# A change to a kernel

A Trainium2 kernel in Tile for eight cores. Each change is traced through the code before it is run; then its result is given, and at the end why.

## The inputs

From the reference program:

~~~python
D_MODEL = 1024
BATCH = 1
SEQ = 256
DEPTH = 1
CHUNK = 64
HEAD_DIM = 64
FOX_HEADS = 8
HGRN_HEADS = 8
FOX_WIDTH = FOX_HEADS * HEAD_DIM
HGRN_WIDTH = HGRN_HEADS * HEAD_DIM
N_BRANCHES = 2
Q_BLOCK = 128
N_EXPERTS = 16
N_GROUPS = 4
EXPERTS_PER_GROUP = N_EXPERTS // N_GROUPS
TOP_K = 2
D_EXPERT = D_MODEL
MOE_BLOCK = 512
LN_EPS = 1e-5
RMS_EPS = 1e-6
MASK_VALUE = -1e30
ALPHA = (2 * DEPTH) ** 0.25
BETA = (8 * DEPTH) ** -0.25
IN_SIZES = (FOX_WIDTH, FOX_WIDTH, FOX_WIDTH, FOX_HEADS, HGRN_WIDTH, HGRN_WIDTH, HGRN_WIDTH, HGRN_WIDTH, N_BRANCHES * D_MODEL)
N_IN = sum(IN_SIZES)
VALUE_SLOTS = (2, 6)
FOX_F_SLOT = 3
kernel_name = 'hybrid_fox_hgrn2_grouped_moe_deepnorm'
_drawn_inputs = setup_float32
def setup_float32(seed: int = 0) -> dict:
    key = jax.random.key(0)
    ks = jax.random.split(key, 24)
    nrm = jax.random.normal
    f32 = jnp.float32
    col_scale = jnp.concatenate([jnp.full((s,), BETA if i in VALUE_SLOTS else 1.0, f32) for i, s in enumerate(IN_SIZES)])
    fox_f_off = sum(IN_SIZES[:FOX_F_SLOT])
    b_in = 0.02 * nrm(ks[4], (DEPTH, N_IN), f32)
    b_in = b_in.at[:, fox_f_off:fox_f_off + FOX_HEADS].add(jnp.linspace(1.0, 4.0, FOX_HEADS))
    return {
        'x': nrm(ks[0], (BATCH, SEQ, D_MODEL), f32),
        'ln_in_g': 1.0 + 0.02 * nrm(ks[1], (D_MODEL,), f32),
        'ln_in_b': 0.02 * nrm(ks[2], (D_MODEL,), f32),
        'w_in': nrm(ks[3], (DEPTH, D_MODEL, N_IN), f32) * D_MODEL ** -0.5 * col_scale,
        'b_in': b_in,
        'w_fox_branch': nrm(ks[5], (DEPTH, FOX_WIDTH, D_MODEL), f32) * FOX_WIDTH ** -0.5 * BETA,
        'hgrn_lb_logits': 0.1 * nrm(ks[6], (DEPTH, HGRN_WIDTH), f32),
        'hgrn_norm_g': 1.0 + 0.02 * nrm(ks[7], (DEPTH, HGRN_WIDTH), f32),
        'w_hgrn_branch': nrm(ks[8], (DEPTH, HGRN_WIDTH, D_MODEL), f32) * HGRN_WIDTH ** -0.5 * BETA,
        'w_mix_out': nrm(ks[9], (DEPTH, D_MODEL, D_MODEL), f32) * D_MODEL ** -0.5 * BETA,
        'b_mix_out': 0.02 * nrm(ks[10], (DEPTH, D_MODEL), f32),
        'ln1_g': 1.0 + 0.02 * nrm(ks[11], (DEPTH, D_MODEL), f32),
        'ln1_b': 0.02 * nrm(ks[12], (DEPTH, D_MODEL), f32),
        'router_w': nrm(ks[13], (D_MODEL, N_EXPERTS), f32) * D_MODEL ** -0.5,
        'router_b': 0.01 * nrm(ks[14], (N_EXPERTS,), f32),
        'expert_w1': nrm(ks[15], (DEPTH, N_EXPERTS, D_MODEL, D_EXPERT), f32) * D_MODEL ** -0.5,
        'expert_w3': nrm(ks[16], (DEPTH, N_EXPERTS, D_MODEL, D_EXPERT), f32) * D_MODEL ** -0.5 * BETA,
        'expert_w2': nrm(ks[17], (DEPTH, N_EXPERTS, D_EXPERT, D_MODEL), f32) * D_EXPERT ** -0.5 * BETA,
        'ln2_g': 1.0 + 0.02 * nrm(ks[18], (DEPTH, D_MODEL), f32),
        'ln2_b': 0.02 * nrm(ks[19], (DEPTH, D_MODEL), f32),
    }
def setup_float32(seed=0):
    import zlib
    import numpy as np
    out = dict(_drawn_inputs(seed))
    spreads = {}
    factors = {'hgrn_norm_g': 22.971,
     'ln2_g': 24.3,
     'ln2_b': 23.848,
     'b_mix_out': 2.724,
     'router_b': 2.692}
    for name, (base, spread) in spreads.items():
        noise = np.random.default_rng([zlib.crc32(name.encode()), seed]).standard_normal(out[name].shape)
        drawn = base * np.exp(spread * noise) if base else spread * noise
        out[name] = __import__('jax').numpy.asarray(drawn.astype(out[name].dtype))
    for name, factor in factors.items():
        out[name] = (out[name] * factor).astype(out[name].dtype)
    return out
def setup_inputs():
    return {k: jnp.asarray(v).astype(jnp.bfloat16) for k, v in setup_float32(0).items()}
~~~

## The kernel

This version passes the check below. Parts that the changes do not touch are left out, as marked.

~~~python
import ml_dtypes
import numpy as np
import concourse.bass as bass
from concourse import mybir
F32 = mybir.dt.float32
BF = mybir.dt.bfloat16
AF = mybir.ActivationFunctionType
OP = mybir.AluOpType
AX = mybir.AxisListType
GROUPS = [list(range(8))]
ALPHA = 2.0 ** 0.25
# ... lines 12 to 17 stand in the diff
    return {
        "w_fox_branch": (None, None, ALL8),
        "w_hgrn_branch": (None, None, ALL8),
        "hgrn_norm_g": (None, ALL8),
        "w_mix_out": (None, ALL8, None),
        "expert_w1": (None, ALL8, None, None),
        "expert_w3": (None, ALL8, None, None),
        "expert_w2": (None, ALL8, None, None),
    }
def _consts():
    i = np.arange(128)
    r, c = i[:, None], i[None, :]
    cols = {}
    cols["U"] = (r <= c)
    levels = []
    masks = []
    for j in range(7):
        m = 64 >> j
        ref = (i // (2 * m)) * 2 * m + m - 1
        right = i > ref
        M = np.zeros((128, 128))
        for t in range(128):
            if right[t]:
                M[ref[t] + 1 : t + 1, t] = 1
            else:
                M[t + 1 : ref[t] + 1, t] = 1
        levels.append(M)
        tr = i[right]
        masks.append(((r // (2 * m)) == (tr[None, :] // (2 * m))) & (~right[:, None]))
    seq = [
        ("U", r <= c),
        ("L4", levels[4]), ("L5", levels[5]), ("L6", levels[6]),
        ("M70", r > c),
        ("L0", levels[0]), ("L1", levels[1]), ("L2", levels[2]), ("L3", levels[3]),
        ("LM", np.concatenate(masks, 1)),
        ("SU", r < c),
        ("MASK", np.where(c > r, -1e30, 0.0)),
        ("B64", ((r // 64) == (c // 64)) / 64.0),
        ("TOK", ((r % 32) == (c % 32)) / 4.0),
        ("SEL", np.concatenate([((r % 16) == (np.arange(32)[None, :] - 16 * t)) for t in range(2)], 1)),
        ("IOTA", np.broadcast_to(np.arange(64)[None, :], (128, 64))),
    ]
    off, arrs, o = {}, [], 0
    for n, a in seq:
        off[n] = o
        arrs.append(np.asarray(a, dtype=np.float64))
        o += a.shape[1]
    C = np.concatenate(arrs, 1).astype(ml_dtypes.bfloat16)
    ident = np.concatenate([np.eye(128), (np.arange(128)[:, None] == np.arange(128)[None, :] // 32)], 1).astype(ml_dtypes.bfloat16)
    own = np.zeros((8, 128, 2, 32))
    for s in range(8):
        for t in range(2):
            for p in range(16):
                own[s, 16 * s + p, t, 16 * t + p] = 1
    return off, C, ident, own.reshape(8, 128, 64).astype(ml_dtypes.bfloat16)
def kernel(tc, ins, outs):
    nc = tc.nc
    out = outs[0]
    PS = bass.MemoryType.PSUM
    off, Cn, identn, ownn = _consts()
    c_dram = nc.inline_tensor(Cn, name="kconst")
    i_dram = nc.inline_tensor(identn, name="kident")
    o_dram = nc.inline_tensor(ownn, name="kown")
    NC = Cn.shape[1]
    V, S, T, G = nc.vector, nc.scalar, nc.tensor, nc.gpsimd
    with tc.tile_pool(name="sb", bufs=1) as sb, tc.tile_pool(name="ps", bufs=8, space=PS) as psp:
        def bank(name, dt=F32):
            return psp.tile([128, 512 if dt == F32 else 1024], dt, name=name, tag="b")
        spid = nc.sync.partition_id()
        vpid = nc.vector.partition_id()
        S.preload_act_table_set(LNEXP)
        x = ins["x"]
        xs = sb.tile([128, 2, 1024], BF, name="xs")
        nc.sync.dma_start(out=xs[:, 0, :], in_=x[0, 0:128, :])
        nc.scalar.dma_start(out=xs[:, 1, :], in_=x[0, 128:256, :])
        ident = sb.tile([128, 256], BF, name="ident")
        nc.scalar.dma_start(out=ident[:], in_=i_dram[:, :])
        lnrow = sb.tile([16, 128], BF, name="lnrow")
        G.dma_start(out=lnrow[0:8, :], in_=ins["ln_in_g"].rearrange("(a b) -> a b", b=128))
        G.dma_start(out=lnrow[8:16, :], in_=ins["ln_in_b"].rearrange("(a b) -> a b", b=128))
        vrow = sb.tile([4, 7, 256], BF, name="vrow")
        VN = ("ln_in_g", "ln_in_b", "b_mix_out", "ln1_g", "ln1_b", "ln2_g", "ln2_b")
        for i_, n in enumerate(VN):
            v = ins[n]
            v = (v if len(v.shape) == 1 else v[0]).rearrange("(q c) -> q c", q=4)
            G.dma_start(out=vrow[:, i_, :], in_=v)
        w_in = ins["w_in"]
        W = sb.tile([128, 8, 706], BF, name="W")
        bro = sb.tile([1, 706], BF, name="bro")
        b_in = ins["b_in"]
        V.memset(W[:, :, 193:194], 0.0)
        V.memset(bro[:, 193:194], 0.0)
        SEGS = ((2056, 2, 512, 64, 194), (1536, 1, 0, 1, 192), (1544, 2, 1536, 64, 322), (0, 3, 512, 64, 0), (3592, 2, 1024, 128, 450))
        def wload(base, nseg, step, n, dst):
            wv = w_in[0].rearrange("(k p) n -> p k n", p=128)
            for s in range(nseg):
                nc.sync.dma_start(
                    out=W[:, :, dst + s * n : dst + (s + 1) * n],
                    in_=wv[:, :, bass.ds(spid * n + (base + s * step), n)],
                )
        def bload(base, nseg, step, n, dst):
            for s in range(nseg):
                nc.sync.dma_start(
                    out=bro[:, dst + s * n : dst + (s + 1) * n],
                    in_=b_in[:, bass.ds(spid * n + (base + s * step), n)],
                )
        for a in SEGS[:4]:
            wload(*a)
        for a in SEGS[:4]:
            bload(*a)
        cst = sb.tile([128, NC], BF, name="cst")
        nc.sync.dma_start(out=cst[:], in_=c_dram[:, :])
        ngrow = sb.tile([1, 64], BF, name="ngrow")
        nc.sync.dma_start(out=ngrow[:], in_=ins["hgrn_norm_g"][:, :])
        wload(*SEGS[4])
        bload(*SEGS[4])
        own = sb.tile([128, 64], BF, name="own")
        nc.sync.dma_start(out=own[:], in_=o_dram[bass.ds(spid, 1), :, :].rearrange("o p f -> (o p) f"))
        WB = sb.tile([128, 8, 128], BF, name="WB")
        nc.sync.dma_start(out=WB[0:64], in_=ins["w_fox_branch"][0].rearrange("(r c) n -> c r n", c=64))
        nc.sync.dma_start(out=WB[64:128], in_=ins["w_hgrn_branch"][0].rearrange("(r c) n -> c r n", c=64))
        WM = sb.tile([128, 1024], BF, name="WM")
        nc.sync.dma_start(out=WM[:], in_=ins["w_mix_out"][0])
        RW = sb.tile([128, 8, 16], BF, name="RW")
        nc.sync.dma_start(out=RW[:], in_=ins["router_w"].rearrange("(k p) e -> p k e", p=128))
        rbrow = sb.tile([1, 16], BF, name="rbrow")
        nc.sync.dma_start(out=rbrow[:], in_=ins["router_b"].rearrange("(o e) -> o e", o=1))
        EW = {}
        chunks = []
        for nm, e in (("expert_w1", 0), ("expert_w3", 0), ("expert_w1", 1), ("expert_w3", 1), ("expert_w2", 0), ("expert_w2", 1)):
            tl = sb.tile([128, 8, 1024], BF, name=f"{nm}_{e}")
            src = ins[nm][0, e].rearrange("(k p) n -> p k n", p=128)
            for k in range(0, 8, 2):
                chunks.append(nc.sync.dma_start(out=tl[:, k : k + 2, :], in_=src[:, k : k + 2, :]))
# ... lines 152 to 166 stand in the diff
        V.memset(ones[:], 1.0)
        eps_ln = sb.tile([128, 1], F32, name="eps_ln")
        V.memset(eps_ln[:], LN_EPS)
        eps_rms = sb.tile([128, 1], F32, name="eps_rms")
        V.memset(eps_rms[:], RMS_EPS)
        one_c = sb.tile([128, 1], F32, name="one_c")
        V.memset(one_c[:], 1.0)
        tokc = sb.tile([128, 128], F32, name="tokc")
        V.tensor_copy(tokc[:], cc("TOK"))
# ... lines 176 to 183 stand in the diff
                V.bn_stats(out=st[:, j, :], in_=xs[:, t, 512 * j : 512 * j + 512])
            mv = sb.tile([128, 2], F32, name=f"mv{t}")
            V.bn_aggr(out=mv[:], in_=st[:].rearrange("p a b -> p (a b)"))
# ... lines 187 to 282 stand in the diff
                sl = slot(h, j)
                hp = slice(64 * h, 64 * h + 64)
                T.matmul(
                    PT[h][:, 64 * j : 64 * j + 64].rearrange("p (n m) -> p n m", m=m),
                    KD[hp, sl, :], right(QD[hp, sl, :], m), start=True, stop=True,
# ... lines 288 to 301 stand in the diff
            T.matmul(o, vH[:, h, :], AD[:, h, :], start=True, stop=False)
            if h == 1:
                T.matmul(o, vH[:, 0, :], AD[:, 2, :], start=False, stop=False)
            for j in range(7):
                m = 64 >> j
                T.matmul(
# ... lines 308 to 313 stand in the diff
        T.matmul(msp[:, 0:128], cc("B64"), sq[:], start=True, stop=True)
# ... lines 315 to 364 stand in the diff
                (r,) = c.sems
                tot = 0
                for d, s_ in zip(dst, src):
                    tot += c.remote_dma_broadcast_einops(d, s_, remote_sem=r, repeat=pat)
                c.wait_inc(r, tot, acquire=[d for d in dst])
        def alltoall(dst, src, pat):
            with tc.collective(replica_groups=GROUPS, shared_outs=[dst], sems=1) as c:
                (r,) = c.sems
                tot = c.remote_dma_broadcast_einops(dst, src, remote_sem=r, rearrange=pat)
                c.wait_inc(r, tot, acquire=[dst])
        allgather([oall[:]], [snd[:]], "R p f -> S p R f")
        gp = bank("gp")
        for gi in range(2):
            o = gp[:, 256 * gi : 256 * gi + 256]
            for k in range(8):
                T.matmul(o, W[:, k, 450 + 128 * gi : 578 + 128 * gi], xT[:, k, :], start=(k == 0), stop=False)
            T.matmul(o, bro[:, 450 + 128 * gi : 578 + 128 * gi], ones256[:], start=False, stop=True)
        gt = sb.tile([128, 512], F32, name="gt", tag="s_gt")
        V.tensor_scalar(gt[:], gp[:], -40.0, None, OP.max)
# ... lines 384 to 389 stand in the diff
                T.matmul(rp[32 * q : 32 * q + 32, 0:256], own[:, 32 * t : 32 * t + 32], xh[:, t, 256 * q : 256 * q + 256], start=(t == 0), stop=(t == 1))
        res = sb.tile([128, 256], F32, name="res")
        V.tensor_tensor(res[:], rp[:, 0:256], vecs["ln_in_g"], OP.mult)
        V.tensor_tensor(res[:], res[:], vecs["ln_in_b"], OP.add)
        V.scalar_tensor_tensor(res[:], res[:], ALPHA, vecs["b_mix_out"], OP.mult, OP.add)
        yF, yH = bank("yF"), bank("yH")
        for r in range(8):
            T.matmul(yF[:, 0:256], WB[0:64, r, :], oall[0:64, r, :], start=(r == 0), stop=(r == 7))
            T.matmul(yH[:, 0:256], WB[64:128, r, :], oall[64:128, r, :], start=(r == 0), stop=(r == 7))
        m1 = sb.tile([128, 256], F32, name="m1")
        m2 = sb.tile([128, 256], F32, name="m2")
        mx = sb.tile([128, 256], BF, name="mx")
        V.tensor_tensor(m1[:], yF[:, 0:256], gt[:, 0:256], OP.mult)
        V.tensor_tensor(m2[:], yH[:, 0:256], gt[:, 256:512], OP.mult)
        V.tensor_tensor(mx[:], m1[:], m2[:], OP.add)
        zs = sb.tile([128, 2, 1024], BF, name="zs")
        def evac(dst, src, i):
            if i % 2 == 0:
                V.tensor_copy(dst, src)
            else:
                S.activation(out=dst, in_=src, func=AF.Copy)
        for t in range(2):
            for n in range(2):
                zp = bank(f"zp{t}{n}")
                T.matmul(zp[:], mx[:, 128 * t : 128 * t + 128], WM[:, 512 * n : 512 * n + 512], start=True, stop=True)
                evac(zs[:, t, 512 * n : 512 * n + 512], zp[:], n)
        zr1 = sb.tile([128, 2, 1024], BF, name="zr1")
        alltoall(zr1[:].rearrange("p t f -> p (t f)"), zs[:].rearrange("p t f -> p (t f)"), "R (S p) f -> S (R p) f")
        def reduce_rows(src, name):
            p = bank(name)
            for q in range(4):
                for t in range(2):
                    T.matmul(p[32 * q : 32 * q + 32, 0:256], cst[:, off["SEL"] + 32 * t : off["SEL"] + 32 * t + 32], src[:, t, 256 * q : 256 * q + 256], start=(t == 0), stop=(t == 1))
            return p
        def layer_norm_rows(z, g, b, name):
            st = sb.tile([128, 6], F32, name=name + "_st")
            V.bn_stats(out=st[:], in_=z[:])
            mv = sb.tile([128, 2], F32, name=name + "_mv")
            V.bn_aggr(out=mv[:], in_=st[:])
            V.scalar_tensor_tensor(mv[:, 1:2], mv[:, 0:1], mv[:, 0:1], mv[:, 1:2], OP.mult, OP.add)
            sp = bank(name + "_sp")
            T.matmul(sp[:, 0:2], tokc[:], mv[:], start=True, stop=True)
            mt = sb.tile([128, 2], F32, name=name + "_mt")
            V.tensor_copy(mt[:], sp[:, 0:2])
            rv = sb.tile([128, 1], F32, name=name + "_rv")
            V.scalar_tensor_tensor(rv[:], mt[:, 0:1], mt[:, 0:1], mt[:, 1:2], OP.mult, OP.subtract)
            S.activation(out=rv[:], in_=rv[:], func=AF.Ln, bias=eps_ln[:], scale=-1.0)
            S.activation(out=rv[:], in_=rv[:], func=AF.Exp, scale=-0.5)
            u = sb.tile([128, 256], F32, name=name + "_u")
            V.scalar_tensor_tensor(u[:], z[:], mt[:, 0:1], g[:], OP.subtract, OP.mult)
            o = sb.tile([128, 256], BF, name=name + "_o")
            V.scalar_tensor_tensor(o[:], u[:], rv[:, 0:1], b, OP.mult, OP.add)
            return o
        z1p = reduce_rows(zr1, "z1p")
        z1 = sb.tile([128, 256], F32, name="z1")
        V.tensor_tensor(z1[:], z1p[:, 0:256], res[:], OP.add)
        x1 = layer_norm_rows(z1, vecs["ln1_g"], vecs["ln1_b"], "l1")
        XW = 1040
        X = sb.tile([32, XW], BF, name="X")
        for q in range(4):
            src, dst = x1[32 * q : 32 * q + 32, :], X[:, 256 * q : 256 * q + 256]
            if q % 2 == 0:
                G.tensor_copy(dst, src)
            else:
                S.activation(out=dst, in_=src, func=AF.Copy)
        xtp = bank("xtp", BF)
        for j in range(2):
            T.transpose(xtp[:, 128 * j : 128 * j + 128], x1[:, 128 * j : 128 * j + 128], ident[:, 0:128])
        x1T = sb.tile([128, 2, 128], BF, name="x1T")
        V.tensor_copy(x1T[:], xtp[:, 0:256].rearrange("p (j t) -> p j t", j=2))
        lgp = bank("lgp")
        for q in range(4):
            for j in range(2):
                T.matmul(lgp[0:32, 0:16], x1T[:, j, 32 * q : 32 * q + 32], RW[:, 2 * q + j, :], start=(q == 0 and j == 0), stop=False)
        T.matmul(lgp[0:32, 0:16], ones[0:1, 0:32], rbrow[:], start=False, stop=True)
        lg = sb.tile([32, 4, 4], F32, name="lg")
        V.tensor_copy(lg[:], lgp[0:32, 0:16].rearrange("p (g e) -> p g e", g=4))
        gm = sb.tile([32, 4], F32, name="gm")
        V.tensor_reduce(gm[:], lg[:], AX.X, OP.max)
        m1x = sb.tile([32, 1], F32, name="m1x")
        V.tensor_reduce(m1x[:], gm[:], AX.X, OP.max)
        V.tensor_scalar(gm[:], gm[:], m1x[:, 0:1], -1e30, OP.is_lt, OP.mult)
        V.tensor_tensor(lg[:], lg[:], gm[:].unsqueeze(2).broadcast_to([32, 4, 4]), OP.add)
# ... lines 473 to 475 left out
        V.tensor_scalar(nm1[:], m1x[:], -1.0, None, OP.mult)
        ew = sb.tile([32, 16], F32, name="ew")
        S.activation(out=ew[:], in_=lg[:].rearrange("p g e -> p (g e)"), func=AF.Exp, bias=nm1[:], scale=1.0)
        den = sb.tile([32, 1], F32, name="den")
        V.scalar_tensor_tensor(ew[:], lg[:].rearrange("p g e -> p (g e)"), t8[:, 1:2], ew[:], OP.is_ge, OP.mult, accum_out=den[:])
        V.reciprocal(den[:], den[:])
        V.tensor_scalar(X[:, 1024:1040], ew[:], den[:, 0:1], None, OP.mult)
        XA = sb.tile([128, 2, XW], BF, name="XA")
        allgather([XA[:, 0, :], XA[:, 1, :]], [X[0:16, :], X[16:32, :]], "R p f -> S (R p) f")
# ... lines 485 to 488 left out
        rkp = bank("rkp")
        T.matmul(rkp[:, 0:4], cc("SU"), mk[:].rearrange("p t e -> p (t e)"), start=True, stop=False)
        T.matmul(rkp[:, 2:4], ones[:], mk[:, 0, :], start=False, stop=True)
        rk = sb.tile([128, 4], F32, name="rk")
        V.scalar_tensor_tensor(rk[:], mk[:].rearrange("p t e -> p (t e)"), 1000.0, rkp[:, 0:4], OP.mult, OP.add)
        V.tensor_scalar(rk[:], rk[:], -1000.0, None, OP.add)
        P = sb.tile([128, 4, CAP], BF, name="P")
        V.tensor_tensor(P[:], cc("IOTA", 64).unsqueeze(1).broadcast_to([128, 4, CAP]), rk[:].unsqueeze(2).broadcast_to([128, 4, CAP]), OP.is_equal)
        PG = sb.tile([128, 4, CAP], BF, name="PG")
        V.tensor_tensor(PG[:], P[:], go[:].rearrange("p t e -> p (t e)").unsqueeze(2).broadcast_to([128, 4, CAP]), OP.mult)
        pgp = bank("pgp", BF)
        for t in range(2):
            T.transpose(pgp[:, 128 * t : 128 * t + 128], PG[:, 2 * t : 2 * t + 2, :].rearrange("p e s -> p (e s)"), ident[:, 0:128])
        PGT = sb.tile([128, 256], BF, name="PGT")
        V.tensor_copy(PGT[:], pgp[:, 0:256])
        xg = sb.tile([128, 8, 128], BF, name="xg", tag="s_D")
        for kg in range(2):
            xp = bank(f"xp{kg}")
            for k in range(4):
                kk = 4 * kg + k
                for t in range(2):
                    T.matmul(xp[:, 128 * k : 128 * k + 128], XA[:, t, 128 * kk : 128 * kk + 128], P[:, 2 * t : 2 * t + 2, :].rearrange("p e s -> p (e s)"), start=(t == 0), stop=(t == 1))
            evac(xg[:, 4 * kg : 4 * kg + 4, :], xp[:].rearrange("p (k s) -> p k s", k=4), kg)
        yp = [bank("yp0"), bank("yp1")]
        hTs = []
        for e in range(2):
            hp_ = {}
            for nm in ("expert_w1", "expert_w3"):
                hb = bank(f"h_{nm}_{e}")
                hp_[nm] = hb
                for m in range(8):
                    for k in range(8):
                        T.matmul(hb[:, CAP * m : CAP * m + CAP], EW[nm, e][:, k, 128 * m : 128 * m + 128], xg[:, k, CAP * e : CAP * e + CAP], start=(k == 0), stop=(k == 7))
            hs = sb.tile([128, 512], F32, name=f"hs{e}", tag="s_gt" if e == 0 else "hs1")
            S.activation(out=hs[:], in_=hp_["expert_w1"][:], func=AF.Silu)
            hT = sb.tile([128, 8, CAP], BF, name=f"hT{e}")
            V.tensor_tensor(hT[:].rearrange("p m s -> p (m s)"), hs[:], hp_["expert_w3"][:], OP.mult)
            hTs.append(hT)
# ... lines 527 to 534 left out
        for t in range(2):
            for n in range(2):
                sp = bank(f"sp{t}{n}")
# ... lines 538 to 540 left out
        alltoall(yr[:].rearrange("p t f -> p (t f)"), ys[:].rearrange("p t f -> p (t f)"), "R (S p) f -> S (R p) f")
        z2p = reduce_rows(yr, "z2p")
        z2 = sb.tile([128, 256], F32, name="z2")
        V.scalar_tensor_tensor(z2[:], x1[:], ALPHA, z2p[:, 0:256], OP.mult, OP.add)
        o2 = layer_norm_rows(z2, vecs["ln2_g"], vecs["ln2_b"], "l2")
        O = sb.tile([32, 1024], BF, name="O", tag="s_QD")
        for q in range(4):
            src, dst = o2[32 * q : 32 * q + 32, :], O[:, 256 * q : 256 * q + 256]
            if q % 2 == 0:
                V.tensor_copy(dst, src)
            else:
                S.activation(out=dst, in_=src, func=AF.Copy)
        OA = oall[:].rearrange("p (t a) f -> p t (a f)", t=2)
        allgather([OA[:, 0, :], OA[:, 1, :]], [O[0:16, :], O[16:32, :]], "R p f -> S (R p) f")
        for t in range(2):
            nc.sync.dma_start(out=out[0, 128 * t : 128 * t + 128, :], in_=OA[:, t, :])
~~~

## The check

Each version is built for the chip and then run in the instruction-level simulator with its race detector on. The run must end, and the outputs must be finite and agree with the reference within bounds. A version can fail by a data race, a semaphore race, a deadlock, NaN or inf, wrong values, a read of memory that it has not written, or a refusal by the build. The simulator fills memory that was never written with NaN and refuses most reads of bytes that still belong to an earlier tile. Tile gives a tile its slot at its first write; tiles of one tag take their slots in the order in which the code first writes them, while other ready work may be reordered; a deadlock over slots is found when the kernel is built. The race detector takes semaphore waits and drains, with what follows from them, as order. Queue order serves between TensorE's matmuls and transposes, except in the row-tile case below; on another engine it does not order a compute instruction's write after an earlier compute instruction's read, whatever the distance. It also counts as data races, when nothing orders them, two engines on one PSUM bank and 32-partition quadrant, reads included; two matmuls from different row tiles of one tiling mode into one bank and quadrant; and two Pool instructions in which different Q7 cores both read or both write the same 16 partitions, the cores being counted from each operand's start partition. A wait on an engine's compute instruction covers its earlier compute instructions. Most reads of SBUF or PSUM bytes last written under another tensor's name are refused, padding included.

## Change 1, to the kernel above

~~~diff
--- before.py
+++ after.py
@@ -12,6 +12,7 @@
 LN_EPS = 1e-5
 RMS_EPS = 1e-6
 CAP = 64
+LAG = 2
 LNEXP = "natural_log_exp_and_others"
 ALL8 = ("core_a", "core_b", "hbm")
 def input_shard_spec():
@@ -152,15 +153,8 @@
             EW[nm, e] = tl
         def gate_chunk(i, inst):
             tc.add_manual_dep(chunks[i].ins, inst.ins.name, mybir.DependencyInfo(mybir.DependencyClass.Sync, mybir.DependencyReason.DATA), reason="pace")
-        vecs = {}
-        for i_ in range(0, 7, 2):
-            n = min(2, 7 - i_)
-            vp = bank(f"vp{i_}")
-            T.matmul(vp[:, 0 : 256 * n], ident[0:4, 128:256], vrow[:, i_ : i_ + n, :], start=True, stop=True)
-            vt = sb.tile([128, n, 256], BF, name=f"vt{i_}")
-            S.activation(out=vt[:], in_=vp[:, 0 : 256 * n].rearrange("p (a b) -> p a b", a=n), func=AF.Copy)
-            for a in range(n):
-                vecs[VN[i_ + a]] = vt[:, a, :]
+        for i_ in range(LAG, 24):
+            gate_chunk(i_, chunks[i_ - LAG])
         def cc(name, n=128):
             return cst[:, off[name] : off[name] + n]
         ones = sb.tile([128, 128], BF, name="ones")
@@ -176,8 +170,9 @@
         lnp = bank("lnp", BF)
         T.transpose(lnp[:, 0:16], lnrow[:], ident[0:16, 0:16])
         lngb = sb.tile([128, 16], F32, name="lngb")
-        V.tensor_copy(lngb[:], lnp[:, 0:16])
         xh = sb.tile([128, 2, 1024], BF, name="xh")
+        pt = [bank(f"pt{kg}", BF) for kg in range(2)]
+        mvs = []
         for t in range(2):
             st = sb.tile([128, 2, 6], F32, name=f"st{t}")
             for j in range(2):
@@ -187,96 +182,129 @@
             rs = sb.tile([128, 1], F32, name=f"rs{t}")
             S.activation(out=rs[:], in_=mv[:, 1:2], func=AF.Ln, bias=eps_ln[:], scale=1.0)
             S.activation(out=rs[:], in_=rs[:], func=AF.Exp, scale=-0.5)
+            mvs.append((mv, rs))
             V.tensor_scalar(xh[:, t, :], xs[:, t, :], mv[:, 0:1], rs[:, 0:1], OP.subtract, OP.mult)
+            for kk in range(8):
+                kg, k = kk // 4, kk % 4
+                T.transpose(pt[kg][:, 256 * k + 128 * t : 256 * k + 128 * t + 128], xh[:, t, 128 * kk : 128 * kk + 128], ident[:, 0:128])
+        V.tensor_copy(lngb[:], lnp[:, 0:16])
         xT = sb.tile([128, 8, 256], BF, name="xT")
-        for kg in range(2):
-            pt = bank(f"pt{kg}", BF)
-            for k in range(4):
-                for t in range(2):
-                    kk = 4 * kg + k
-                    T.transpose(pt[:, 256 * k + 128 * t : 256 * k + 128 * t + 128], xh[:, t, 128 * kk : 128 * kk + 128], ident[:, 0:128])
-            for k in range(4):
-                kk = 4 * kg + k
-                src = pt[:, 256 * k : 256 * k + 256]
-                if k % 2 == 0:
-                    V.tensor_scalar(xT[:, kk, :], src, lngb[:, kk : kk + 1], lngb[:, 8 + kk : 9 + kk], OP.mult, OP.add)
-                else:
-                    S.activation(out=xT[:, kk, :], in_=src, func=AF.Identity, bias=lngb[:, 8 + kk : 9 + kk], scale=lngb[:, kk : kk + 1])
-        tokp = [bank(f"tokp{t}") for t in range(2)]
+        for kk in range(8):
+            kg, k = kk // 4, kk % 4
+            src = pt[kg][:, 256 * k : 256 * k + 256]
+            if kk % 2 == 0 or kk == 7:
+                V.tensor_scalar(xT[:, kk, :], src, lngb[:, kk : kk + 1], lngb[:, 8 + kk : 9 + kk], OP.mult, OP.add)
+            else:
+                S.activation(out=xT[:, kk, :], in_=src, func=AF.Identity, bias=lngb[:, 8 + kk : 9 + kk], scale=lngb[:, kk : kk + 1])
+        ones256 = sb.tile([1, 256], BF, name="ones256")
+        V.memset(ones256[:], 1.0)
+        tokp = bank("tokp")
+        tv = tokp[:, 0:388].rearrange("p (t n) -> p t n", t=2)
         for t in range(2):
             for k in range(8):
-                T.matmul(tokp[t][:, 0:194], xT[:, k, 128 * t : 128 * t + 128], W[:, k, 128:322], start=(k == 0), stop=False)
-            T.matmul(tokp[t][:, 0:194], ones[0:1, :], bro[:, 128:322], start=False, stop=True)
+                T.matmul(tv[:, t, :], xT[:, k, 128 * t : 128 * t + 128], W[:, k, 128:322], start=(k == 0), stop=False)
+            T.matmul(tv[:, t, :], ones[0:1, :], bro[:, 128:322], start=False, stop=True)
         dmp = bank("dmp")
         for qi, c0 in enumerate((194, 322, 386)):
+            for k in range(8):
+                for h in range(2):
+                    o = dmp[64 * h : 64 * h + 64, 128 * qi : 128 * qi + 128]
+                    T.matmul(o, W[:, k, c0 : c0 + 64], xT[:, k, 128 * h : 128 * h + 128], start=(k == 0), stop=False)
             for h in range(2):
                 o = dmp[64 * h : 64 * h + 64, 128 * qi : 128 * qi + 128]
-                for k in range(8):
-                    T.matmul(o, W[:, k, c0 : c0 + 64], xT[:, k, 128 * h : 128 * h + 128], start=(k == 0), stop=False)
                 T.matmul(o, bro[:, c0 : c0 + 64], ones[0:1, :], start=False, stop=True)
         qkp = bank("qkp")
         for k in range(8):
             T.matmul(qkp[:, 0:256], W[:, k, 0:128], xT[:, k, :], start=(k == 0), stop=False)
-        ones256 = sb.tile([1, 256], BF, name="ones256")
-        V.memset(ones256[:], 1.0)
         T.matmul(qkp[:, 0:256], bro[:, 0:128], ones256[:], start=False, stop=True)
         za = sb.tile([128, 2, 66], F32, name="za")
         zr = sb.tile([128, 2, 66], F32, name="zr")
-        for t in range(2):
-            S.activation(out=za[:, t, :], in_=tokp[t][:, 64:130], func=AF.Abs)
-            V.tensor_scalar(zr[:, t, :], tokp[t][:, 64:130], -1.0, 0.0, OP.mult, OP.max)
+        S.activation(out=za[:], in_=tv[:, :, 64:130], func=AF.Abs)
         S.activation(out=za[:], in_=za[:], func=AF.Exp, scale=-1.0)
+        V.tensor_scalar(zr[:], tv[:, :, 64:130], -1.0, 0.0, OP.mult, OP.max)
         S.activation(out=za[:], in_=za[:], func=AF.Ln, bias=one_c[:])
-        V.tensor_tensor(zr[:], zr[:], za[:], OP.add)
         sph = sb.tile([128, 2, 66], BF, name="sph")
         spl = sb.tile([128, 2, 66], BF, name="spl")
+        V.tensor_tensor(zr[:], zr[:], za[:], OP.add)
         V.tensor_copy(sph[:], zr[:])
         V.tensor_tensor(spl[:], zr[:], sph[:], OP.subtract)
         vF = sb.tile([128, 2, 64], BF, name="vF")
         vH = sb.tile([128, 2, 64], BF, name="vH")
-        for t in range(2):
-            V.tensor_copy(vF[:, t, :], tokp[t][:, 0:64])
-            V.tensor_copy(vH[:, t, :], tokp[t][:, 130:194])
         EA, EB = bank("EA"), bank("EB")
-        for h in range(2):
-            bo = off["L4"] if h == 0 else off["U"]
-            for dst, co in ((EA, off["L0"]), (EB, bo)):
-                o = dst[64 * h : 64 * h + 64, :]
-                T.matmul(o, sph[:, h, 2:66], cst[:, co : co + 512], start=True, stop=False)
-                T.matmul(o, spl[:, h, 2:66], cst[:, co : co + 512], start=False, stop=True)
-        D = sb.tile([128, 8, 128], BF, name="D", tag="s_D")
-        S.activation(out=D[:, 0:4, :], in_=EA[:].rearrange("p (a b) -> p a b", a=4), func=AF.Exp, scale=-1.0)
-        S.activation(out=D[:, 4:8, :], in_=EB[:].rearrange("p (a b) -> p a b", a=4), func=AF.Exp, scale=-1.0)
+        for dst, cos in ((EA, (off["L0"], off["L0"])), (EB, (off["L4"], off["U"]))):
+            for hl, sp_ in enumerate((sph, spl)):
+                for h in range(2):
+                    T.matmul(dst[64 * h : 64 * h + 64, :], sp_[:, h, 2:66], cst[:, cos[h] : cos[h] + 512], start=(hl == 0), stop=(hl == 1))
         xc = sb.tile([128, 3, 128], F32, name="xc")
         V.tensor_scalar(xc[:, 0, :], dmp[:, 0:128], -1.0, -40.0, OP.mult, OP.max)
         V.tensor_scalar(xc[:, 1:3, :], dmp[:, 128:384].rearrange("p (a b) -> p a b", a=2), -40.0, None, OP.max)
         sg = sb.tile([128, 3, 128], F32, name="sg")
-        S.activation(out=sg[:], in_=xc[:], func=AF.Exp, scale=-1.0)
-        S.activation(out=sg[:], in_=sg[:], func=AF.Ln, bias=one_c[:])
         kq = sb.tile([128, 3, 128], BF, name="kq")
         sgx = sb.tile([128, 2, 128], F32, name="sgx")
+        D = sb.tile([128, 8, 128], BF, name="D", tag="s_D")
+        S.activation(out=sg[:, 0:2, :], in_=xc[:, 0:2, :], func=AF.Exp, scale=-1.0)
+        S.activation(out=sg[:, 0:2, :], in_=sg[:, 0:2, :], func=AF.Ln, bias=one_c[:])
         S.activation(out=kq[:, 0, :], in_=sg[:, 0, :], func=AF.Exp, scale=-1.0)
-        S.activation(out=sgx[:], in_=sg[:, 1:3, :], func=AF.Exp, scale=-1.0)
+        S.activation(out=sgx[:, 0, :], in_=sg[:, 1, :], func=AF.Exp, scale=-1.0)
         V.tensor_tensor(kq[:, 1, :], sgx[:, 0, :], dmp[:, 128:256], OP.mult)
-        ngp = bank("ngp")
-        T.matmul(ngp[0:64, 0:1], ngrow[:, :], ones[0:1, 0:1], start=True, stop=True)
-        T.matmul(ngp[64:128, 0:1], ngrow[:, :], ones[0:1, 0:1], start=True, stop=True)
-        ng = sb.tile([128, 1], F32, name="ng")
-        V.tensor_copy(ng[:], ngp[:, 0:1])
-        gg = sb.tile([128, 128], F32, name="gg")
-        V.scalar_tensor_tensor(gg[:], sgx[:, 1, :], ng[:, 0:1], dmp[:, 256:384], OP.mult, OP.mult)
+        S.activation(out=D[:, 0:4, :], in_=EA[:].rearrange("p (a b) -> p a b", a=4), func=AF.Exp, scale=-1.0)
+        S.activation(out=D[:, 4:8, :], in_=EB[:].rearrange("p (a b) -> p a b", a=4), func=AF.Exp, scale=-1.0)
+        qT = sb.tile([64, 256], BF, name="qT")
+        kT = sb.tile([64, 256], BF, name="kT")
+        V.tensor_scalar(qT[:], qkp[0:64, 0:256], 0.125, None, OP.mult)
+        V.tensor_copy(kT[:], qkp[64:128, 0:256])
+        V.tensor_copy(vH[:], tv[:, :, 130:194])
+        V.tensor_copy(vF[:], tv[:, :, 0:64])
+        spb = sb.tile([128, 4, 128], BF, name="spb")
+        G.tensor_copy(spb[:, 0:2, :], sph[:, :, 0:1].broadcast_to([128, 2, 128]))
+        G.tensor_copy(spb[:, 2:4, :], spl[:, :, 0:1].broadcast_to([128, 2, 128]))
         KD = sb.tile([128, 8, 128], BF, name="KD", tag="s_KD")
         QD = sb.tile([128, 8, 128], BF, name="QD", tag="s_QD")
-        V.tensor_tensor(KD[:], D[:], kq[:, 0:1, :].broadcast_to([128, 8, 128]), OP.mult)
-        V.tensor_tensor(QD[:], D[:], kq[:, 1:2, :].broadcast_to([128, 8, 128]), OP.mult)
+        for a in range(2):
+            sl = slice(4 * a, 4 * a + 4)
+            V.tensor_tensor(KD[:, sl, :], D[:, sl, :], kq[:, 0:1, :].broadcast_to([128, 4, 128]), OP.mult)
+            V.tensor_tensor(QD[:, sl, :], D[:, sl, :], kq[:, 1:2, :].broadcast_to([128, 4, 128]), OP.mult)
         kx = sb.tile([128, 128], BF, name="kx")
         V.tensor_copy(kx[64:128, :], KD[0:64, 7, :])
+        scp = bank("scp")
+        scs = (scp[:, 0:128], scp[:, 128:384])
+        def fox_scores(qb):
+            sc, n = scs[qb], 128 * (qb + 1)
+            T.matmul(sc[:, 0:n], qT[:, 128 * qb : 128 * qb + 128], kT[:, 0:n], start=True, stop=False)
+            T.matmul(sc[:, n - 128 : n], ident[:, 0:128], cc("MASK"), start=False, stop=False)
+            for t in range(qb + 1):
+                for hl in range(2):
+                    T.matmul(sc[:, 128 * t : 128 * t + 128], spb[:, 2 * hl + t, :], cc("U"), start=False, stop=(t == qb and hl == 1))
+                    if t == 0 and qb == 1:
+                        T.matmul(sc[:, 128:256], spb[:, 2 * hl + t, :], ones[:], start=False, stop=False)
+        pes, pTs = {}, {}
+        def fox_softmax(qb):
+            sc, n = scs[qb], 128 * (qb + 1)
+            nm = sb.tile([128, 1], F32, name=f"nm{qb}")
+            V.tensor_reduce(nm[:], sc[:, 0:n], AX.X, OP.max, negate=True)
+            pe = sb.tile([128, n], F32, name=f"pe{qb}")
+            sm = sb.tile([128, 1], F32, name=f"sm{qb}")
+            S.activation(out=pe[:], in_=sc[:, 0:n], func=AF.Exp, bias=nm[:], scale=1.0, accum_out=sm[:])
+            V.reciprocal(sm[:], sm[:])
+            pb = sb.tile([128, n], BF, name=f"pb{qb}")
+            V.tensor_scalar(pb[:], pe[:], sm[:, 0:1], None, OP.mult)
+            pes[qb] = pb
+        def fox_trans(qb):
+            n = 128 * (qb + 1)
+            ptp = bank(f"ptp{qb}", BF)
+            for kb in range(qb + 1):
+                T.transpose(ptp[:, 128 * kb : 128 * kb + 128], pes[qb][:, 128 * kb : 128 * kb + 128], ident[:, 0:128])
+            pT = sb.tile([128, n], BF, name=f"pT{qb}")
+            S.activation(out=pT[:], in_=ptp[:, 0:n], func=AF.Copy)
+            pTs[qb] = pT
+        fox_scores(1)
+        fox_scores(0)
         def slot(h, j):
             return j if j < 4 else (j if h == 0 else j + 1)
         def right(ap, m):
             return ap.rearrange("p (n two m) -> p n two m", two=2, m=m)[:, :, 1, :]
         PT = [bank(f"PT{h}") for h in range(2)]
-        PD = [bank(f"PD{h}") for h in range(2)]
+        PD = bank("PD")
         for j in range(7):
             m = 64 >> j
             for h in range(2):
@@ -288,14 +316,17 @@
                 )
         for h in range(2):
             hp = slice(64 * h, 64 * h + 64)
-            T.matmul(PD[h][:, 0:128], kq[hp, 0, :], kq[hp, 1, :], start=True, stop=True)
-        T.matmul(PD[1][:, 128:256], kx[64:128, :], QD[64:128, 4, :], start=True, stop=True)
+            T.matmul(PD[:, 128 * h : 128 * h + 128], kq[hp, 0, :], kq[hp, 1, :], start=True, stop=True)
+        T.matmul(PD[:, 256:384], kx[64:128, :], QD[64:128, 4, :], start=True, stop=True)
+        fox_softmax(1)
         AT = sb.tile([128, 2, 448], BF, name="AT")
         AD = sb.tile([128, 3, 128], BF, name="AD")
         for h in range(2):
             V.tensor_tensor(AT[:, h, :], PT[h][:, 0:448], cst[:, off["LM"] : off["LM"] + 448], OP.mult)
-            V.tensor_tensor(AD[:, h, :], PD[h][:, 0:128], ident[:, 0:128], OP.mult)
-        S.activation(out=AD[:, 2, :], in_=PD[1][:, 128:256], func=AF.Copy)
+        V.tensor_tensor(AD[:, 0:2, :], PD[:, 0:256].rearrange("p (a b) -> p a b", a=2), ident[:, 0:128].unsqueeze(1).broadcast_to([128, 2, 128]), OP.mult)
+        S.activation(out=AD[:, 2, :], in_=PD[:, 256:384], func=AF.Copy)
+        fox_trans(1)
+        fox_softmax(0)
         oTp = bank("oTp")
         for h in range(2):
             o = oTp[64 * h : 64 * h + 64, 0:128]
@@ -308,6 +339,16 @@
                     right(o, m), vH[:, h, :], AT[:, h, 64 * j : 64 * j + 64].rearrange("p (n m) -> p n m", m=m),
                     start=False, stop=(j == 6),
                 )
+        ngp = bank("ngp")
+        T.matmul(ngp[0:64, 0:1], ngrow[:, :], ones[0:1, 0:1], start=True, stop=True)
+        T.matmul(ngp[64:128, 0:1], ngrow[:, :], ones[0:1, 0:1], start=True, stop=True)
+        ng = sb.tile([128, 1], F32, name="ng")
+        S.activation(out=ng[:], in_=ngp[:, 0:1], func=AF.Copy)
+        S.activation(out=sg[:, 2, :], in_=xc[:, 2, :], func=AF.Exp, scale=-1.0)
+        S.activation(out=sg[:, 2, :], in_=sg[:, 2, :], func=AF.Ln, bias=one_c[:])
+        S.activation(out=sgx[:, 1, :], in_=sg[:, 2, :], func=AF.Exp, scale=-1.0)
+        gg = sb.tile([128, 128], F32, name="gg")
+        V.scalar_tensor_tensor(gg[:], sgx[:, 1, :], ng[:, 0:1], dmp[:, 256:384], OP.mult, OP.mult)
         sq = sb.tile([128, 128], BF, name="sq")
         S.activation(out=sq[:], in_=oTp[:, 0:128], func=AF.Square)
         msp = bank("msp")
@@ -315,50 +356,17 @@
         rr = sb.tile([128, 128], F32, name="rr")
         S.activation(out=rr[:], in_=msp[:, 0:128], func=AF.Ln, bias=eps_rms[:])
         S.activation(out=rr[:], in_=rr[:], func=AF.Exp, scale=-0.5)
-        V.tensor_tensor(rr[:], rr[:], gg[:], OP.mult)
-        snd = sb.tile([128, 256], BF, name="snd")
-        for h in range(2):
-            hp = slice(64 * h, 64 * h + 64)
-            V.tensor_tensor(snd[64:128, 128 * h : 128 * h + 128], oTp[hp, 0:128], rr[hp, :], OP.mult)
-        qT = sb.tile([64, 256], BF, name="qT")
-        kT = sb.tile([64, 256], BF, name="kT")
-        S.activation(out=qT[:], in_=qkp[0:64, 0:256], func=AF.Copy, scale=0.125)
-        S.activation(out=kT[:], in_=qkp[64:128, 0:256], func=AF.Copy)
-        spb = sb.tile([128, 4, 128], BF, name="spb")
-        for t in range(2):
-            V.tensor_copy(spb[:, t, :], sph[:, t, 0:1].broadcast_to([128, 128]))
-            V.tensor_copy(spb[:, 2 + t, :], spl[:, t, 0:1].broadcast_to([128, 128]))
-        pTs = []
-        for qb in range(2):
-            sc = bank(f"sc{qb}")
-            n = 128 * (qb + 1)
-            T.matmul(sc[:, 0:n], qT[:, 128 * qb : 128 * qb + 128], kT[:, 0:n], start=True, stop=False)
-            T.matmul(sc[:, n - 128 : n], ident[:, 0:128], cc("MASK"), start=False, stop=False)
-            for t in range(qb + 1):
-                for hl in range(2):
-                    last = t == qb and hl == 1
-                    T.matmul(sc[:, 128 * t : 128 * t + 128], spb[:, 2 * hl + t, :], cc("U"), start=False, stop=last and True)
-                    if t == 0 and qb == 1:
-                        T.matmul(sc[:, 128:256], spb[:, 2 * hl + t, :], ones[:], start=False, stop=False)
-            nm = sb.tile([128, 1], F32, name=f"nm{qb}")
-            V.tensor_reduce(nm[:], sc[:, 0:n], AX.X, OP.max, negate=True)
-            pe = sb.tile([128, n], F32, name=f"pe{qb}")
-            sm = sb.tile([128, 1], F32, name=f"sm{qb}")
-            S.activation(out=pe[:], in_=sc[:, 0:n], func=AF.Exp, bias=nm[:], scale=1.0, accum_out=sm[:])
-            V.reciprocal(sm[:], sm[:])
-            pb = sb.tile([128, n], BF, name=f"pb{qb}")
-            V.tensor_scalar(pb[:], pe[:], sm[:, 0:1], None, OP.mult)
-            ptp = bank(f"ptp{qb}", BF)
-            for kb in range(qb + 1):
-                T.transpose(ptp[:, 128 * kb : 128 * kb + 128], pb[:, 128 * kb : 128 * kb + 128], ident[:, 0:128])
-            pT = sb.tile([128, n], BF, name=f"pT{qb}")
-            V.tensor_copy(pT[:], ptp[:, 0:n])
-            pTs.append(pT)
+        fox_trans(0)
         oF = bank("oF")
         for qb in range(2):
             for kb in range(qb + 1):
                 T.matmul(oF[0:64, 128 * qb : 128 * qb + 128], vF[:, kb, :], pTs[qb][:, 128 * kb : 128 * kb + 128], start=(kb == 0), stop=(kb == qb))
+        snd = sb.tile([128, 256], BF, name="snd")
+        V.tensor_tensor(rr[:], rr[:], gg[:], OP.mult)
         S.activation(out=snd[0:64, :], in_=oF[0:64, 0:256], func=AF.Copy)
+        for h in range(2):
+            hp = slice(64 * h, 64 * h + 64)
+            V.tensor_tensor(snd[64:128, 128 * h : 128 * h + 128], oTp[hp, 0:128], rr[hp, :], OP.mult)
         oall = sb.tile([128, 8, 256], BF, name="oall")
         def allgather(dst, src, pat):
             with tc.collective(replica_groups=GROUPS, shared_outs=[d for d in dst], sems=1) as c:
@@ -384,6 +392,15 @@
         S.activation(out=gt[:], in_=gt[:], func=AF.Exp, scale=-1.0)
         S.activation(out=gt[:], in_=gt[:], func=AF.Ln, bias=one_c[:])
         S.activation(out=gt[:], in_=gt[:], func=AF.Exp, scale=-1.0)
+        vecs = {}
+        for i_ in range(0, 7, 2):
+            n = min(2, 7 - i_)
+            vp = bank(f"vp{i_}")
+            T.matmul(vp[:, 0 : 256 * n], ident[0:4, 128:256], vrow[:, i_ : i_ + n, :], start=True, stop=True)
+            vt = sb.tile([128, n, 256], BF, name=f"vt{i_}")
+            S.activation(out=vt[:], in_=vp[:, 0 : 256 * n].rearrange("p (a b) -> p a b", a=n), func=AF.Copy)
+            for a in range(n):
+                vecs[VN[i_ + a]] = vt[:, a, :]
         rp = bank("rp")
         for q in range(4):
             for t in range(2):
~~~

### Trace

1. The diff, hunk by hunk.
   - `LAG = 2` is added.
   - The `vecs` block (banks `vp0..vp6`) moves to after `gt`. `gate_chunk` calls appear for chunks 2 to 23.
   - The `lngb` copy moves later, and both `pt` banks are filled per `t`.
   - The `xT` loop is flattened. `tokp` goes from two banks to one. `dmp` gets k outer and h inner. EA/EB get hl outer and h inner.
   - The `sg`/`sgx` work is split. `qT`, `kT`, `vF`, `vH` and `spb` move, and `spb` goes to Pool.
   - KD/QD are built in halves. The Fox scores share one bank, `scp`.
   - `PD` goes from two banks to one, and `AD[:, 0:2, :]` is formed in one instruction.
   - `ngp`, `gg`, `fox_trans(0)` and `snd` move.

2. Pacing. The three transfers to examine are i=2, 12 and 23: `gate_chunk(i_, chunks[i_ - LAG])` ties chunk 2 to 0, 12 to 10, and 23 to 21. Could an edge point forward and lock SP? The list has 6 tensors × 4 = 24 entries, so indices 0 to 23 exist. The first argument is the waiting instruction, as the helper's name suggests, and the second is an earlier DMA. Each earlier DMA is already issued on SP and needs nothing from the later one. Every edge points back in program order, so there is no cycle.

3. Input transposes. Is `pt` overfull or mixed? The column is `256*k + 128*t`. The first is 0, a middle one (k=2, t=0) is 512, and the last (k=3, t=1) is 896 to 1023, which is 2048 bytes of bf16. Nothing accumulates, and all eight blocks per bank are written before the `xT` loop in the code. `lngb` is now written after the transposes but before its first read in `V.tensor_scalar(xT...`. Closed.

4. `tokp`. `tv` is 2 × 194 = 388 columns, 1552 bytes, in one bank. Does the t=1 start harm t=0? The group for t=0 ends with its bias matmul before t=1's k=0. The Trainium skill's "PSUM — Partial Sum Buffer" says that the start clears bits, not data. The values of t=0 stay.

5. `dmp`. At qi=0, k=0, two starts hit partitions 0–63 and 64–127, which are separate quadrants. Then k=1..7 alternate, and the two bias matmuls close both groups before qi=1 starts. No open group loses its bits. EA/EB behave alike: hl=0 starts on both halves, then hl=1 adds on both. The offsets are L0/L0, then L4 for h=0 and U for h=1, as before.

6. Gates. `sg[:, 0:2, :]` is written and read before `sg[:, 2, :]`, and `kq` 0 and 1 are written before KD and QD. `sgx[:, 1, :]` is written just before `gg`. `dmp[:, 256:384]` stays live until `gg`. Every read has a writer under its own name.

7. `spb` on Pool. The operands are `sph`/`spl`, both SBUF, all starting at partition 0. `spb[:, 0:2]` holds sph for t=0,1 and `spb[:, 2:4]` holds spl, which matches index `2 * hl + t`. The Q7 cores line up by partition. Legal.

8. `scp`. `fox_scores(1)` starts on columns 128–383, and its last matmul is t=1, hl=1. Only then does `fox_scores(0)` start on 0–127. The bits of block 1 are cleared after it is finished, so its data stands. `fox_softmax(1)` reads after both. The first score matmul uses K=64 rows 0–63 and the others use K=128, so no second row tile of one mode appears. Closed.

9. Bank slots. In first-write order: lnp, pt0, pt1, tokp, dmp, qkp, EA, EB, scp, PT0, PT1, PD, ptp1, oTp, ngp, msp, ptp0, oF, gp, vp0. At scp, lnp and both pt are already read. At PD, the tiles still needed are dmp, scp, PT0, PT1 and PD, five. At ngp, dmp still waits for `gg`, but the live set is about dmp, oTp and ngp. At oF it is oTp, ptp0, msp and oF. No eight live banks block a later one. Later, `vecs` is filled before `res` reads it.

10. `PT`. Here h=0 takes K rows `slice(0, 64)` and h=1 takes `slice(64, 128)`. Each h keeps its own bank PT[h], so row tile 0 and row tile 64 write different banks.

11. `PD`. The old lines wrote `PD[h][:, 0:128]`, one bank per h, and the third product went to `PD[1]` from rows 64–127, again that bank's own row tile. The new line is `T.matmul(PD[:, 128 * h : 128 * h + 128], kq[hp, 0, :], kq[hp, 1, :], ...)`.
   - h=0: operands on partitions 0–63, K=64, M=128, output on partitions 0–127, bytes 0–511 of the bank.
   - h=1: operands on partitions 64–127, K=64, M=128, output on partitions 0–127, bytes 512–1023 of the same bank.
   - Third: `kx[64:128, :]` with `QD[64:128, 4, :]`, row tile 64, bytes 1024–1535.

   Do the first two count as different row tiles of one mode? Both are 64-row products, one at row 0 and one at row 64, and both write all four quadrants. They do.

12. Does anything order h=0 before h=1? The lines are adjacent in the loop, both are on TensorE, and no other engine's result from the first feeds the second. Both read `kq`, written earlier. The disjoint columns do not help: the same skill page says that different row tiles may not access one PSUM bank at the same time, and that such writes raised the collision error. Queue order is all that stands between them, and the check does not accept queue order across row tiles. No semaphore wait arises.

13. AD. `PD[:, 0:256]` viewed as [128,2,128] times the broadcast ident has one PSUM input and legal shapes. `AD[:, 2, :]` reads columns 256–383, the new place of the third product. These indices are right, so values alone would not reveal the conflict.

14. Tail. `ngp` uses K=1 at partition 0 on two column halves. `snd[0:64]` and `snd[64:128]` are each written before the allgather. Nothing further is found.

15. Weighing. Pacing, bank slots and accumulation bits all close. The merged `PD` bank puts row tiles 0 and 64 into the same bank and quadrants with no wait between them, on every schedule that keeps the code's order. The forecast is a reported PSUM conflict between the h=0 and h=1 matmuls.

Verdict before the run: it fails with a data race (chance of passing: 4 in 100).

### Result

The version failed with a data race.

~~~text
concourse.bass_interp.WorkerRaceCondition: Worker process crashed during simulation: 1 (exit code 1), 2 (exit code 1), 3 (exit code 1), 4 (exit code 1), 5 (exit code 1), 6 (exit code 1), 7 (exit code 1), 8 (exit code 1)
Worker 1 raised bass_rust.PsumBankConflict: PSUM bank conflict (core 0): PE WRITE(PD_405) and the earlier PE WRITE(PD_405) both use PSUM bank 4, partitions 0-31, and nothing orders them: the earlier instruction is PE instruction #254 and engine PE is only synchronized with PE instructions through #206. PSUM collision: two Tensor Engine matmuls from different row tiles (stationary operands at SBUF partitions 0 and 64, tiling mode 64x128) write the same PSUM bank quadrant (partitions 0-127 and 0-127) without ordering. The PE array runs different row tiles of one tiling mode concurrently; on trn2 [cut]
Prior Instruction I-420 :  PE Matmult out=[dt.float32@PD_405_set:[[512, 128], [1, 128]]] in=[dt.bfloat16@kq_363_set+128:[[384, 64], [1, 128]], dt.bfloat16@kq_363_set:[[384, 64], [1, 128]]] start_tensor_calc=True stop_tensor_calc=True tile_size=(64, 128) tile_position=(0, 0) ldweights=False  layer=timed_kernel
Current Instruction I-421 :  PE Matmult out=[dt.float32@PD_405_set+128:[[512, 128], [1, 128]]] in=[dt.bfloat16@kq_363_set+24704:[[384, 64], [1, 128]], dt.bfloat16@kq_363_set+24576:[[384, 64], [1, 128]]] start_tensor_calc=True stop_tensor_calc=True tile_size=(64, 128) tile_position=(64, 0) ldweights=False  layer=timed_kernel
Prior Instruction Traceback:
File "kernel.py", line 319, in kernel
T.matmul(PD[:, 128 * h : 128 * h + 128], kq[hp, 0, :], kq[hp, 1, :], start=True, stop=True)
Current Instruction Traceback:
File "kernel.py", li
~~~

## Trying a fix

Steps 11 and 12 found this. I-420 is the h=0 PD product at tile_position (0, 0), I-421 the h=1 product at (64, 0); I-420 is PE instruction #254, while synchronization reaches only #206. Each row tile needs its own bank; the third product shares h=1's.

~~~diff
--- before.py
+++ after.py
@@ -305,5 +305,5 @@
             return ap.rearrange("p (n two m) -> p n two m", two=2, m=m)[:, :, 1, :]
         PT = [bank(f"PT{h}") for h in range(2)]
-        PD = bank("PD")
+        PD = [bank(f"PD{h}") for h in range(2)]
         for j in range(7):
             m = 64 >> j
@@ -317,6 +317,6 @@
         for h in range(2):
             hp = slice(64 * h, 64 * h + 64)
-            T.matmul(PD[:, 128 * h : 128 * h + 128], kq[hp, 0, :], kq[hp, 1, :], start=True, stop=True)
-        T.matmul(PD[:, 256:384], kx[64:128, :], QD[64:128, 4, :], start=True, stop=True)
+            T.matmul(PD[h][:, 0:128], kq[hp, 0, :], kq[hp, 1, :], start=True, stop=True)
+        T.matmul(PD[1][:, 128:256], kx[64:128, :], QD[64:128, 4, :], start=True, stop=True)
         fox_softmax(1)
         AT = sb.tile([128, 2, 448], BF, name="AT")
@@ -324,6 +324,7 @@
         for h in range(2):
             V.tensor_tensor(AT[:, h, :], PT[h][:, 0:448], cst[:, off["LM"] : off["LM"] + 448], OP.mult)
-        V.tensor_tensor(AD[:, 0:2, :], PD[:, 0:256].rearrange("p (a b) -> p a b", a=2), ident[:, 0:128].unsqueeze(1).broadcast_to([128, 2, 128]), OP.mult)
-        S.activation(out=AD[:, 2, :], in_=PD[:, 256:384], func=AF.Copy)
+        for h in range(2):
+            V.tensor_tensor(AD[:, h, :], PD[h][:, 0:128], ident[:, 0:128], OP.mult)
+        S.activation(out=AD[:, 2, :], in_=PD[1][:, 128:256], func=AF.Copy)
         fox_trans(1)
         fox_softmax(0)
~~~

PD0 now receives only row tile 0 and PD1 only row tile 64, so no bank mixes them. The new risk is one more bank. At PD1's first write dmp, scp, PT0, PT1, PD0 and PD1 must be live, six of eight; ptp1 makes seven, and the readers of PT and PD need no later bank. The other merged banks, tokp and scp, hold no second row tile. A fault later in the tail, which the stopped run never reached, remains possible but unlikely. Chance of passing: 90 in 100.

The patched version passed the check.

The run confirms that PD0 and PD1 end the conflict, with no further fault reported; the patched version was not run on a chip. The patch cures the fault by separation and adds no wait. It gives up the merged `PD` bank and the single instruction that formed `AD[:, 0:2, :]` from it, and keeps the rest of the change. No printed line shows another place to mend.

## Why change 1 failed

The rule stands in the Trainium skill's PSUM page and in the text of the check: matmuls from different row tiles of one tiling mode may not use one bank and quadrant unless something orders them, and disjoint columns do not help. Before the change `PD[h][:, 0:128]` gave each row tile its own bank. A chip would be harmed: the page reports error 1004, measured for such writes at 4 or more fp32 columns per matmul, and these have 128.

The trace in hindsight. The forecast before the first run was right. Step 11 decided it, and step 12 showed that nothing but queue order separates the two matmuls. One detail of step 9 is wrong: it counts `msp` and `ptp0` as still needed at `oF`, though the code has already read `msp` into `rr` and copied `ptp0` into `pT` before the first write of `oF`. The slip only overcounts, so that step's conclusion stands. Step 2 took the direction of the pacing edge from "as the helper's name suggests", a guess; the run reached simulation, so no build deadlock came of it. Step 10 is borne out by the patched version, which keeps `PT[h]` in separate banks, and the merged `tokp` and `scp` of steps 4 and 8 pass there too.

To carry over. When PSUM tiles are merged into one bank, compare the SBUF start partitions of the operands of every matmul with K below 128 that writes it: products from different row tiles of one tiling mode, here rows 0 and 64, that write the same 32-partition quadrant need separate banks, a real wait or an explicit drain, even with disjoint columns.
